# A change to a kernel

A Trainium2 kernel in Tile. Each change is traced through the code before it is run; then its result is given, and at the end why.

## The inputs

From the reference program:

~~~python
D_MODEL = 1024
BATCH = 1
SEQ = 1024
DEPTH = 1
HEAD_DIM = 64
N_Q_HEADS = 8
N_KV_HEADS = 2
WINDOW = 128
ATT_BLOCK = 128
N_BUCKETS = 32
MAX_DISTANCE = 128
REC_HEADS = 4
REC_KEY_DIM = 128
REC_VAL_DIM = 128
REC_CHUNK = 64
D_FF = 2816
PLE_DIM = 256
EPS = 1e-6
ATT_Q_W = N_Q_HEADS * HEAD_DIM
ATT_KV_W = N_KV_HEADS * HEAD_DIM
REC_K_W = REC_HEADS * REC_KEY_DIM
REC_V_W = REC_HEADS * REC_VAL_DIM
IN_W = ATT_Q_W + 2 * ATT_KV_W + 2 * REC_K_W + 2 * REC_V_W + 2 * D_MODEL
kernel_name = "hybrid_swa_hgrn2_macaron_block"
_drawn_inputs = setup_inputs
def setup_inputs(seed: int = 0) -> dict:
    key = jax.random.key(seed)
    ks = jax.random.split(key, 24)
    f32 = jnp.float32
    def nrm(k, shape, scale):
        return jax.random.normal(k, shape, f32) * scale
    def gain(k, shape):
        return 1.0 + 0.05 * jax.random.normal(k, shape, f32)
    return {
        "x": nrm(ks[0], (BATCH, SEQ, D_MODEL), 1.0),
        "p": nrm(ks[1], (DEPTH, BATCH, SEQ, PLE_DIM), 1.0),
        "rel_bias": nrm(ks[2], (N_BUCKETS, N_Q_HEADS), 0.5),
        "lb_param": nrm(ks[3], (DEPTH + 1, REC_K_W), 1.0),
        "norm_ffn1": gain(ks[4], (DEPTH, D_MODEL)),
        "w_ffn1_in": nrm(ks[5], (DEPTH, D_MODEL, 2 * D_FF), D_MODEL ** -0.5),
        "w_ffn1_out": nrm(ks[6], (DEPTH, D_FF, D_MODEL), D_FF ** -0.5),
        "norm_mix": gain(ks[7], (DEPTH, D_MODEL)),
        "w_in": nrm(ks[8], (DEPTH, D_MODEL, IN_W), D_MODEL ** -0.5),
        "attn_sinks": nrm(ks[9], (DEPTH, N_Q_HEADS), 1.0),
        "rec_norm": gain(ks[10], (DEPTH, REC_VAL_DIM)),
        "w_att_proj": nrm(ks[11], (DEPTH, ATT_Q_W, D_MODEL), ATT_Q_W ** -0.5),
        "w_rec_proj": nrm(ks[12], (DEPTH, REC_V_W, D_MODEL), REC_V_W ** -0.5),
        "w_out": nrm(ks[13], (DEPTH, D_MODEL, D_MODEL), D_MODEL ** -0.5),
        "norm_ffn2": gain(ks[14], (DEPTH, D_MODEL)),
        "w_ffn2_in": nrm(ks[15], (DEPTH, D_MODEL, 2 * D_FF), D_MODEL ** -0.5),
        "w_ffn2_out": nrm(ks[16], (DEPTH, D_FF, D_MODEL), D_FF ** -0.5),
        "norm_ple": gain(ks[17], (DEPTH, D_MODEL)),
        "w_ple_gate": nrm(ks[18], (DEPTH, D_MODEL, D_MODEL), D_MODEL ** -0.5),
        "w_ple_proj": nrm(ks[19], (DEPTH, PLE_DIM, D_MODEL), PLE_DIM ** -0.5),
        "norm_final": gain(ks[20], (D_MODEL,)),
    }
def setup_inputs(seed=0):
    import zlib
    import numpy as np
    out = dict(_drawn_inputs(seed))
    spreads = {}
    factors = {'norm_ffn1': 2.678,
     'attn_sinks': 8.0,
     'rec_norm': 3.9,
     'norm_ffn2': 3.284,
     'norm_ple': 54.312,
     'rel_bias': 3.733}
    for name, (base, spread) in spreads.items():
        noise = np.random.default_rng([zlib.crc32(name.encode()), seed]).standard_normal(out[name].shape)
        drawn = base * np.exp(spread * noise) if base else spread * noise
        out[name] = __import__('jax').numpy.asarray(drawn.astype(out[name].dtype))
    for name, factor in factors.items():
        out[name] = (out[name] * factor).astype(out[name].dtype)
    return out
~~~

## The kernel

This version passes the check below. Parts that the changes do not touch are left out, as marked.

~~~python
from contextlib import ExitStack
import concourse.bass as bass
import concourse.tile as tile
from concourse import bass_utils, mybir
from concourse._compat import with_exitstack
F32 = mybir.dt.float32
F32R = mybir.dt.float32r
I32 = mybir.dt.int32
AF = mybir.ActivationFunctionType
ALU = mybir.AluOpType
AX = mybir.AxisListType
P = 128
T = 1024
HB = 512
D = 1024
DC = D // P
DFF = 2816
FC = DFF // P
PLE = 256
EPS = 1e-6
NEG = -1e30
ATT_SCALE = 64 ** -0.5
C_AQ, C_AK, C_AV, C_RQ, C_RF, C_RI, C_RG, C_GA, C_GB = 0, 512, 640, 768, 1280, 1792, 2304, 2816, 3840
NB = T // P
HALVES = (slice(0, HB), slice(HB, T))
R_FFN1, R_MIX, R_FFN2, R_PLE, R_FINAL, R_LB0, R_LB1, R_REC = 0, 8, 16, 24, 32, 40, 44, 48
N_ROWS = 49
class InOrder:
    def __init__(self, tc, engine):
        self.tc, self.engine = tc, engine
    def __getattr__(self, name):
        method = getattr(self.engine, name)
        def call(*args, **kwargs):
            return self.tc.keep_in_program_order(method(*args, **kwargs))
        return call
class Engines:
    def __init__(self, tc):
        self.tensor, self.sync, self.gpsimd = tc.nc.tensor, tc.nc.sync, tc.nc.gpsimd
        self.scalar, self.vector = InOrder(tc, tc.nc.scalar), InOrder(tc, tc.nc.vector)
@with_exitstack
def kernel_body(ctx: ExitStack, tc: tile.TileContext, x, p, rel_bias, lb_param, norm_ffn1, w_ffn1_in,
                      w_ffn1_out, norm_mix, w_in, attn_sinks, rec_norm, w_att_proj, w_rec_proj, w_out,
                      norm_ffn2, w_ffn2_in, w_ffn2_out, norm_ple, w_ple_gate, w_ple_proj, norm_final,
                      c_ident, c_onehot, c_negrow, c_levels, out):
    nc = Engines(tc)
    const = ctx.enter_context(tc.tile_pool(name="const", bufs=1))
    blk_pool = ctx.enter_context(tc.tile_pool(name="blk", bufs=38))
    stage = ctx.enter_context(tc.tile_pool(name="stage", bufs=3))
    wpool = ctx.enter_context(tc.tile_pool(name="wpool", bufs=7))
    scr_pool = ctx.enter_context(tc.tile_pool(name="scr", bufs=5))
    small = ctx.enter_context(tc.tile_pool(name="small", bufs=3))
    psum = ctx.enter_context(tc.tile_pool(name="psum", bufs=8, space=bass.MemoryType.PSUM))
    dram = ctx.enter_context(tc.tile_pool(name="dram", bufs=1, space=bass.MemoryType.DRAM))
    def blk(dt=F32, name="blk"):
        return blk_pool.tile([P, T], dt, name=name, tag="blk")
    def scr(name="scr"):
        return scr_pool.tile([P, HB], F32, name=name, tag="scr")
    def bank():
        return psum.tile([P, HB], F32, name="ps", tag="ps")
    def f32(t):
        return t.bitcast(F32)
    ident = const.tile([P, P], F32, name="ident")
    nc.sync.dma_start(ident, c_ident)
    levels = const.tile([P, 320], I32, name="levels")
    warm = const.tile([P, 1], F32, name="warm")
    nc.vector.memset(warm, 0.0)
    nc.scalar.activation(warm, warm, AF.Silu)
    def split(src, dt_hi, dt_lo, hi_eng=None, lo_eng=None):
        (hi_eng or nc.scalar.copy)(dt_hi, src)
        (lo_eng or nc.vector).tensor_sub(dt_lo, src, f32(dt_hi))
    GROUPS = (6, 6, 5, 5)
    PAIRED = (0, 4, 1, 5, 2, 6, 3, 7)
    PLAIN = 2
    def cols(w, c, n=P, k0=0, kc=DC):
        return w[k0 * P:(k0 + kc) * P, c:c + n].rearrange("(k p) c -> p k c", p=P)
    def load_cols(*a, **kw):
        return lambda raw: nc.sync.dma_start(raw.rearrange("p (k c) -> p k c", c=P), cols(*a, **kw))
    def load_aq(i):
        def load(raw):
            rv = raw.rearrange("p (k j c) -> p k j c", j=2, c=64)
            for j in range(2):
                nc.sync.dma_start(rv[:, :, j, :], cols(w_in[0], C_AQ + (4 * j + i) * 64, 64))
        return load
    def load_att_proj(c):
        def load(raw):
            for j in range(2):
                nc.sync.dma_start(
                    raw[64 * j:64 * j + 64, :].rearrange("p (k c) -> p k c", c=P),
                    w_att_proj[0, 256 * j:256 * j + 256, c * P:(c + 1) * P].rearrange("(k p) c -> p k c", p=64))
        return load
    def plan_ffn(n, w_up, w_down):
        f0 = 0
        for f in range(FC):
            yield f"gate{n}.{f}", DC, load_cols(w_up, f * P)
            yield f"up{n}.{f}", DC, load_cols(w_up, DFF + f * P)
        for gn in GROUPS:
            for c in range(DC):
                yield f"down{n}.{f0}.{c}", gn, load_cols(w_down, c * P, P, f0, gn)
            f0 += gn
    HEAD = (("ri", C_RI), ("rf", C_RF), ("rq", C_RQ), ("rg", C_RG))
    GATES = [f"g{n}{c}" for c in range(DC) for n in "ab"]
    MIX = ["av", "ak", "aq0", "aq1", *GATES[0:3], "aq2", *GATES[3:6], "aq3"]
    MIX += [f"{n}{hh}" for hh in range(4) for n, _ in HEAD] + GATES[6:]
    def plan_mix():
        c0 = {f"{n}{hh}": c + hh * P for hh in range(4) for n, c in HEAD}
        c0.update({f"g{n}{c}": (C_GA, C_GB)["ab".index(n)] + c * P for c in range(DC) for n in "ab"})
        c0.update({"av": C_AV, "ak": C_AK})
        for key in MIX:
            yield key, DC, load_aq(int(key[2])) if key[:2] == "aq" else load_cols(w_in[0], c0[key])
        for c in range(DC):
            yield f"pa{c}", 4, load_att_proj(c)
            yield f"pb{c}", 4, load_cols(w_rec_proj[0], c * P, P, 0, 4)
        for c in PAIRED:
            yield f"out{c}", DC, load_cols(w_out[0], c * P)
    def plan_ple():
        for r in range(2):
            for c in range(DC):
                yield f"ple{r}.{c}", DC, load_cols(w_ple_gate[0], c * P)
    plan = [*plan_ffn(1, w_ffn1_in[0], w_ffn1_out[0]), *plan_mix(), *plan_ffn(2, w_ffn2_in[0], w_ffn2_out[0]),
            *plan_ple()]
    raws, items, where = [], [], {}
    def plain(key):
        return int(key.split(".")[1]) < PLAIN
    for r, (key, _, _) in enumerate(plan):
        if key[:2] != "up" or plain(key):
            where[key] = len(items)
            items.append((r, key[:4] == "gate" and not plain(key)))
    prepared = [{} for _ in items]
    done = [0, 0]
    def load_to(r):
        while len(raws) < min(r, len(plan)):
            i = len(raws)
            raw = stage.tile([P, plan[i][1] * P], F32, name="wraw", tag="wraw")
            plan[i][2](raw)
            raws.append(raw)
    def parts(src, n, lo_eng=None):
        hi = wpool.tile([P, n], F32R, name="whi", tag="w")
        lo = wpool.tile([P, n], F32R, name="wlo", tag="w")
        split(src, hi, lo, lo_eng=lo_eng)
        return [(hi[:, i:i + HB], lo[:, i:i + HB]) for i in range(0, n, HB)] if n == T else (hi, lo)
    def columns_step(i, r):
        load_to(r + 3)
        n = plan[r][1] * P
        hi = wpool.tile([P, n], F32R, name="whi", tag="w")
        lo = wpool.tile([P, n], F32R, name="wlo", tag="w")
        split(raws[r], hi, lo, lo_eng=nc.gpsimd if plan[r][0][:3] == "ple" else None)
        raws[r] = None
        prepared[i]["w"] = hi, lo
    def halves_step(i, r, step):
        w = prepared[i]
        if step == 1:
            load_to(r + 3)
# ... lines 153 to 159 left out
        elif step == 3:
            s = blk(name="wsum")
            nc.vector.tensor_sub(s[:, 0:HB], raws[r][:, 0:HB], raws[r + 1][:, 0:HB])
            nc.vector.tensor_sub(s[:, HB:T], raws[r][:, HB:T], w.pop("s")[:, HB:T])
            w["S3"], w["S4"] = parts(s, T)
            raws[r] = None
            load_to(r + 4)
        else:
            t = wpool.tile([P, T], F32R, name="whl", tag="w")
            split(raws[r + 1][:, HB:T], t[:, 0:HB], t[:, HB:T])
            w["A22"] = t[:, 0:HB], t[:, HB:T]
            raws[r + 1] = None
            load_to(r + 5)
    def ensure(i, step=1):
        while done < [min(i, len(items) - 1), step] and done[0] < len(items):
            k, n = done
            r, halves = items[k]
            if n == (4 if halves else 1):
                if k == len(items) - 1:
                    return
                done[:] = [k + 1, 0]
                continue
            if halves:
                halves_step(k, r, n + 1)
            else:
                columns_step(k, r)
            done[1] = n + 1
    deferred = []
    def flush():
        while deferred:
            deferred.pop(0)()
    def weights(key):
        i = where[key]
        ensure(i)
        ensure(i + 1)
        flush()
        return prepared[i].pop("w")
    def passes(w, k, xs):
        wh = w[0][:, k * P:(k + 1) * P]
        wl = w[1][:, k * P:(k + 1) * P]
        return (wh, xs[k][0]), (wh, xs[k][1]), (wl, xs[k][0])
    side = []
    def side_step():
        if side:
            side[0][0] -= 1
            if side[0][0] == 0:
                side.pop(0)[1]()
    def gemm_steps(w, kc, xs, ps):
        for k in range(kc):
            for n, (wk, xk) in enumerate(passes(w, k, xs)):
                for b in range(2):
                    nc.tensor.matmul(ps[b], wk, xk[:, HALVES[b]], start=(k == 0 and n == 0),
                                     stop=(k == kc - 1 and n == 2))
            side_step()
            yield
    def product7(key, right, post, before={}):
        i = where[key]
        w = prepared[i]
        def step(n):
            for f in before.get(n, ()):
                f()
        def prod(ps, left, rt, first=True):
            wh, wl = w.pop(left)
            for k in range(4):
                xh, xl = right[k][rt]
                ks = slice(k * P, (k + 1) * P)
                for n, (a, b) in enumerate(((wh, xh), (wh, xl), (wl, xh))):
                    nc.tensor.matmul(ps, a[:, ks], b, start=first and k + n == 0, stop=k == 3 and n == 2,
                                     skip_group_check=not first)
                side_step()
        ensure(i, 2)
        step(1)
        a = bank()
        prod(a, "A11", "B11")
        flush()
        ensure(i, 3)
        step(2)
        b = bank()
# ... lines 238 to 244 left out
        nc.vector.tensor_add(u2, b, p1)
        ensure(i, 4)
        step(4)
        prod(a, "A12", "B21", first=False)
        u4 = scr("u4")
        nc.vector.tensor_add(u4, e, u2)
        ensure(i + 1, 1)
        step(5)
        g = bank()
# ... lines 254 to 258 left out
        post.c22(g, u4)
        ensure(i + 1, 2)
        step(7)
        prod(g, "A22", "T4", first=False)
        post.c12(f, u4)
        deferred.append(lambda: post.c21(g, u2))
    class Halves:
        def __init__(self):
            self.x, self.t = {}, {}
        def put(self, k, hi, lo):
            if k:
                h, l = blk(F32R, "xh"), blk(F32R, "xl")
                ts = [(h[:, sl], l[:, sl]) for sl in HALVES]
            else:
                ts = [(t[:, HALVES[0]], t[:, HALVES[1]]) for t in (blk(F32R, "xhl"), blk(F32R, "xhl2"))]
            for b, sl in enumerate(HALVES):
                hi(sl, ts[b][0])
            for b, sl in enumerate(HALVES):
                lo(sl, ts[b][1], f32(ts[b][0]))
                self.t[f"B{k + 1}{b + 1}"] = ts[b]
        def put_x(self, k):
            x = self.x[k]
            self.put(k, lambda sl, hi: nc.scalar.copy(hi, x[:, sl]),
                     lambda sl, lo, hi: nc.vector.tensor_sub(lo, x[:, sl], hi))
        def parts(self, src, a, b):
            hi, lo = blk(F32R, "xh"), blk(F32R, "xl")
            split(src, hi, lo)
            self.t[a], self.t[b] = [(hi[:, sl], lo[:, sl]) for sl in HALVES]
        def sums(self):
            be, bo = self.x.pop(0), self.x.pop(1)
            self.t13, self.t24 = t13, t24 = blk(name="xsum"), blk(name="xsum")
            nc.vector.tensor_sub(t13[:, 0:HB], be[:, HB:T], be[:, 0:HB])
            nc.vector.tensor_sub(t13[:, HB:T], bo[:, HB:T], be[:, HB:T])
            nc.vector.tensor_add(t24[:, 0:HB], t13[:, HB:T], be[:, 0:HB])
            nc.vector.tensor_sub(t24[:, HB:T], bo[:, 0:HB], t24[:, 0:HB])
        def p24(self):
            self.parts(self.t24, "T2", "T4")
            del self.t24
        def p13(self):
            self.parts(self.t13, "T1", "T3")
            del self.t13
        def all(self):
            self.sums()
            self.p24()
            self.p13()
        def __getitem__(self, n):
            return self.t[n]
    def product8(n, f, xt, order, before={}):
        def step(i):
            for a in before.get(i, ()):
                a()
        if f == 0:
            ensure(where[f"up{n}.{f}"])
        ws_ = [weights(f"gate{n}.{f}"), None]
        pg, pu = [bank(), bank()], [bank(), bank()]
        for i, c in enumerate(order):
            step(i)
            xs = [xt[c % 4][f"B{c // 4 + 1}{b + 1}"] for b in range(2)]
            for j, ps in enumerate((pg, pu)):
                if ws_[j] is None:
                    ws_[j] = weights(f"up{n}.{f}")
                wh, wl = (w[:, c * P:(c + 1) * P] for w in ws_[j])
                for m, (w, part) in enumerate(((wh, 0), (wh, 1), (wl, 0))):
                    for b in range(2):
                        nc.tensor.matmul(ps[b], w, xs[b][part], start=i == 0 and m == 0, stop=i == DC - 1 and m == 2)
                side_step()
        step(DC)
        return pg, pu
    def gemm(key, kc, xs):
        w = weights(key)
        ps = [bank(), bank()]
        for _ in gemm_steps(w, kc, xs, ps):
            pass
        return ps
    def sums(acc, nt=NB):
        v = small.tile([P, nt], F32, name="st_v", tag="st_v")
        for t0 in range(0, nt, 4):
            n = min(4, nt - t0)
            ps = bank()
            for t in range(n):
                nc.tensor.transpose(ps[:, t * P:(t + 1) * P], acc[:, (t0 + t) * P:(t0 + t + 1) * P], ident)
            nc.vector.tensor_reduce(v[:, t0:t0 + n], ps[:, 0:n * P].rearrange("p (t q) -> p t q", q=P), AX.X,
                                    ALU.add)
        return v
    def rsqrt_steps(v, n_feat, nt=NB):
        nc.vector.tensor_scalar(v, v, 1.0 / n_feat, EPS, ALU.mult, ALU.add)
        bits = small.tile([P, nt], I32, name="st_b", tag="st_b")
        nc.vector.tensor_scalar(bits, v.bitcast(I32), -0.5, 1597463007.0, ALU.mult, ALU.add)
        r = bits.bitcast(F32)
        nc.vector.tensor_scalar_mul(v, v, -0.5)
        for _ in range(3):
            yield
            r2 = small.tile([P, nt], F32, name="st_r2", tag="st_r2")
            nc.vector.tensor_mul(r2, r, r)
            nc.vector.tensor_mul(r2, r2, v)
            rn = small.tile([P, nt], F32, name="st_r", tag="st_r")
            nc.vector.scalar_tensor_tensor(rn, r2, 1.5, r, ALU.add, ALU.mult)
            r = rn
        return r
    def rsqrt(v, n_feat, nt=NB):
        steps = rsqrt_steps(v, n_feat, nt)
        while True:
            try:
                next(steps)
            except StopIteration as e:
                return e.value
    def stats(acc, n_feat, nt=NB):
        return rsqrt(sums(acc, nt), n_feat, nt)
    def bcast(r, name):
        rb = blk(name=name)
        for b in range(2):
            ps = bank()
            for t in range(4):
                nc.tensor.transpose(ps[:, t * P:(t + 1) * P], r[:, 4 * b + t:4 * b + t + 1].to_broadcast([P, P]),
                                    ident)
            nc.scalar.copy(rb[:, HALVES[b]], ps)
        return rb
    R = {}
    def stats_later(acc, first_at=5, then=3):
        def first():
            R["r"] = stats(acc, D)
        def second():
            R["rstd"] = bcast(R["r"], "rstd")
        R.pop("rstd", None)
        side.extend([[first_at, first], [then, second]])
    def add_square(acc, h, c):
        if c == 0:
            nc.scalar.activation(acc, h, AF.Square)
        else:
            for b, sl in enumerate(HALVES):
                sq = scr("sq")
                nc.scalar.activation(sq, h[:, sl], AF.Square)
                (nc.vector if b and c == DC - 1 else nc.gpsimd).tensor_add(acc[:, sl], acc[:, sl], sq)
    def prep(h, gcol, name):
        hi = blk(F32R, name + "h")
        lo = blk(F32R, name + "l")
        for sl in HALVES:
            nc.scalar.activation(hi[:, sl], h[:, sl], AF.Copy, scale=gcol)
        for sl in HALVES:
            nc.vector.scalar_tensor_tensor(lo[:, sl], h[:, sl], gcol, f32(hi)[:, sl], ALU.mult, ALU.subtract)
        return hi, lo
    rows = const.tile([64, P], F32, name="rows")
    nc.sync.dma_start(rows[R_FFN1:R_FFN1 + DC, :], norm_ffn1.rearrange("o (c q) -> (o c) q", q=P))
    xcol = {}
    for i, c in enumerate(PAIRED):
        xcol[c] = blk(name="xcol")
        nc.sync.dma_start(xcol[c].rearrange("p (t q) -> p t q", q=P),
                          x[0, :, c * P:(c + 1) * P].rearrange("(t p) q -> p t q", p=P))
        if i == 1:
            load_to(2)
    for r0, src in ((R_MIX, norm_mix), (R_FFN2, norm_ffn2), (R_PLE, norm_ple)):
        nc.sync.dma_start(rows[r0:r0 + DC, :], src.rearrange("o (c q) -> (o c) q", q=P))
    nc.sync.dma_start(rows[R_FINAL:R_FINAL + DC, :], norm_final.rearrange("(c q) -> c q", q=P))
    nc.sync.dma_start(rows[R_LB0:R_LB0 + 8, :], lb_param.rearrange("l (c q) -> (l c) q", q=P))
    nc.sync.dma_start(rows[R_REC:R_REC + 1, :], rec_norm)
    nc.sync.dma_start(levels, c_levels)
    rel_t = const.tile([32, 8], F32, name="rel_t")
    nc.sync.dma_start(rel_t, rel_bias)
    onehot = blk(name="onehot")
    nc.sync.dma_start(onehot[0:32, 0:384], c_onehot)
    nc.sync.dma_start(onehot[0:8, 384:768], c_negrow)
    sinks = const.tile([P, 8], F32, name="sinks")
    nc.sync.dma_start(sinks, attn_sinks.to_broadcast([P, 8]))
    pcol = const.tile([P, N_ROWS], F32, name="pcol")
    def gain(r, c):
        return pcol[:, r + c:r + c + 1]
    ps = bank()
    nc.tensor.transpose(ps[:, 0:DC], rows[0:DC, :], ident[0:DC, 0:DC])
    nc.vector.tensor_copy(pcol[:, 0:DC], ps[:, 0:DC])
    hspill = dram.tile([DC, P, T], F32, name="hspill")
    aspill = dram.tile([2, FC, P, T], F32, name="aspill")
    xv = const.tile([P, NB], F32, name="xv")
    xt = [Halves() for _ in range(4)]
    def take_x(c):
        h = blk(name="hT")
        pair, k = xt[c % 4], c // 4
        ps = [bank(), bank()]
        src = xcol.pop(c)
        for b in range(2):
            for t in range(4):
                nc.tensor.transpose(ps[b][:, t * P:(t + 1) * P], src[:, (4 * b + t) * P:(4 * b + t + 1) * P], ident)
        g = gain(R_FFN1, c)
        pair.put(k, lambda sl, hi: nc.scalar.activation(hi, ps[sl.start // HB], AF.Copy, scale=g),
                 lambda sl, lo, hi: nc.vector.scalar_tensor_tensor(lo, ps[sl.start // HB], g, hi, ALU.mult,
                                                                   ALU.subtract))
        for b, sl in enumerate(HALVES):
            nc.scalar.copy(h[:, sl], ps[b])
        pair.x[k] = blk(name="xe")
        nc.vector.tensor_scalar_mul(pair.x[k], h, g)
        nc.sync.dma_start(hspill[c], h)
    xrow = {}
    def load_rows(ts):
        for t in ts:
            xrow[t] = blk(name="xrow")
            nc.sync.dma_start(xrow[t], x[0, t * P:(t + 1) * P, :])
    def squares(ts):
        for t in ts:
            r = xrow.pop(t)
            nc.scalar.activation(r, r, AF.Square, accum_out=xv[:, t:t + 1])
    def first_rstd():
        R["rstd"] = bcast(rsqrt(xv, D), "rstd")
    def first_units(xt):
        us = [Gated(1, f) for f in range(2)]
        take_x(0)
        take_x(4)
        before = {i: [lambda c=PAIRED[i + 1]: take_x(c)] for i in range(1, 7)}
        before[4].append(xt[0].sums)
        before[5].append(xt[0].p24)
        before[6].append(xt[0].p13)
        us[0].keep(*product8(1, 0, xt, PAIRED, before))
        us[1].keep(*product8(1, 1, xt, PAIRED, {
            0: [xt[1].sums, xt[1].p24], 1: [xt[1].p13], 2: [xt[2].sums, xt[2].p24], 4: [xt[2].p13],
            5: [xt[3].sums, xt[3].p24], 7: [lambda: ensure(where["gate1.2"], 2)]}))
        return {
            2: {1: [lambda: load_rows((0, 1))], 2: [xt[3].p13, lambda: load_rows((2, 3)), lambda: squares((0, 1))],
                3: [lambda: load_rows((4, 5)), lambda: squares((2, 3))],
                4: [lambda: load_rows((6, 7)), lambda: squares((4, 5))], 5: [lambda: squares((6, 7)), first_rstd]},
            3: {4: [us[0].rest], 6: [us[1].rest]}}
    def small_params():
        ps = bank()
        nc.tensor.transpose(ps[:, 0:N_ROWS], rows[0:N_ROWS, :], ident[0:N_ROWS, 0:N_ROWS])
        nc.vector.tensor_copy(pcol[:, DC:], ps[:, DC:N_ROWS])
    lb = const.tile([P, 4], F32, name="lb")
    lb1 = const.tile([P, 4], F32, name="lb1")
    reld = dram.tile([8, P * 384], F32, name="reld")
    def parameters():
        small_params()
        ps = bank()
        nc.tensor.matmul(ps[0:8, 0:384], rel_t, onehot[0:32, 0:384], start=True, stop=True)
        relrow = small.tile([8, 384], F32, name="relrow", bufs=1)
        nc.vector.tensor_add(relrow, ps[0:8, 0:384], onehot[0:8, 384:768])
        nc.sync.dma_start(reld.rearrange("h (r k) -> h r k", k=384),
                            relrow.rearrange("h (o k) -> h o k", o=1).to_broadcast([8, P, 384]))
        lbm = small.tile([P, 4], F32, name="lbm", bufs=1)
        nc.vector.tensor_max(lbm, pcol[:, R_LB0:R_LB0 + 4], pcol[:, R_LB1:R_LB1 + 4])
        lbe = small.tile([P, 2, 4], F32, name="lbe", bufs=1)
        for j, r in enumerate((R_LB0, R_LB1)):
            nc.vector.tensor_sub(lbe[:, j, :], pcol[:, r:r + 4], lbm)
        nc.scalar.activation(lbe, lbe, AF.Exp)
        lbs = small.tile([P, 4], F32, name="lbs", bufs=1)
        nc.vector.tensor_add(lbs, lbe[:, 0, :], lbe[:, 1, :])
        nc.vector.reciprocal(lbs, lbs)
        nc.vector.tensor_mul(lb, lbe[:, 0, :], lbs)
        nc.vector.tensor_scalar(lb1, lb, -1.0, 1.0, ALU.mult, ALU.add)
    side.append([40, parameters])
    class Gated:
        def __init__(self, n, f):
            self.n, self.f = n, f
            self.g, self.u = blk(name="a"), blk(name="u")
        def silu(self, sl):
            nc.scalar.activation(self.g[:, sl], self.g[:, sl], AF.Silu)
        def keep(self, pg, pu):
            for b, sl in enumerate(HALVES):
                nc.scalar.copy(self.g[:, sl], pg[b])
            for b, sl in enumerate(HALVES):
                nc.scalar.copy(self.u[:, sl], pu[b])
        def rest(self):
            nc.vector.tensor_mul(self.g, self.g, R["rstd"])
            nc.scalar.activation(self.g, self.g, AF.Silu)
            self.out()
        def all(self, pg, pu):
            for b, sl in enumerate(HALVES):
                nc.vector.tensor_mul(self.g[:, sl], pg[b], R["rstd"][:, sl])
                self.silu(sl)
            for b, sl in enumerate(HALVES):
                nc.vector.tensor_copy(self.u[:, sl], pu[b])
            self.out()
        def out(self):
            nc.gpsimd.tensor_mul(self.u, self.u, R["rstd"])
            nc.gpsimd.tensor_mul(self.g, self.g, self.u)
            nc.sync.dma_start(aspill[self.n - 1, self.f], self.g)
        def c11(self, a):
            sl = HALVES[0]
            nc.vector.tensor_mul(self.g[:, sl], a, R["rstd"][:, sl])
            self.silu(sl)
        def c22(self, g, u4):
            nc.vector.tensor_add(self.u[:, HALVES[1]], g, u4)
        def c12(self, f, u4):
            sl = HALVES[1]
            nc.vector.tensor_add(self.g[:, sl], f, u4)
            nc.vector.tensor_mul(self.g[:, sl], self.g[:, sl], R["rstd"][:, sl])
            self.silu(sl)
        def c21(self, g, u2):
            nc.vector.tensor_add(self.u[:, HALVES[0]], g, u2)
            self.out()
    def swiglu(n, xt, next_row, after, first):
        araw, gs = {}, {}
        def fetch(f):
            araw[f] = blk(name="araw")
            nc.sync.dma_start(araw[f], aspill[n - 1, f])
        def part(f):
            gs[f] = split_blk(araw.pop(f), "g")
        last = {3: [lambda: fetch(0), lambda: fetch(1)], 6: [lambda: part(0), lambda: fetch(2), lambda: fetch(3)],
                7: [lambda: part(1), lambda: fetch(4)]}
        before = {**first(xt), FC - 1: last}
        for f in range(PLAIN, FC):
            product7(f"gate{n}.{f}", xt, Gated(n, f), before.get(f, {}))
        hT = []
        nxt = []
# ... lines 558 to 561 left out
        for c in range(DC):
            h = blk(name="hT")
            nc.sync.dma_start(h, hspill[c])
            hT.append(h)
        f0 = 0
        for gi, gn in enumerate(GROUPS):
            final = gi == len(GROUPS) - 1
            def down(c, ps, final=final):
                for b, sl in enumerate(HALVES):
                    nc.vector.scalar_tensor_tensor(hT[c][:, sl], ps[b], 0.5, hT[c][:, sl], ALU.mult, ALU.add)
                if final:
                    nxt.append(prep(hT[c], gain(next_row, c), "xg"))
                    add_square(acc, hT[c], c)
                    after(c, hT[c])
# ... lines 576 to 578 left out
            for c in range(DC):
                if not final and c == 0:
                    fetch(f1)
                ps = gemm(f"down{n}.{f0}.{c}", gn, [gs[f] for f in range(f0, f1)])
                deferred.append(lambda c=c, ps=ps, down=down: down(c, ps))
                if not final and c < GROUPS[gi + 1]:
                    if c + 1 < GROUPS[gi + 1]:
                        fetch(f1 + c + 1)
# ... lines 587 to 591 left out
    def split_blk(src, name):
        hi, lo = blk(F32R, name + "h"), blk(F32R, name + "l")
        for sl in HALVES:
            split(src[:, sl], hi[:, sl], lo[:, sl])
        return hi, lo
    def spill(c, h):
        nc.sync.dma_start(hspill[c], h)
    _, xg, acc = swiglu(1, xt, R_MIX, spill, first_units)
    stats_later(acc)
    tasks = {}
    queue = []
    def proj_task(key):
        w = weights(key)
        ps = [bank(), bank()]
        yield from gemm_steps(w, DC, xg, ps)
        deferred.append(lambda: projected(key, ps))
    def projected(key, ps):
        if key in GATES:
            j, c = "ab".index(key[1]), int(key[2:])
            for b, sl in enumerate(HALVES):
                o = scr("gl")
                nc.vector.tensor_mul(o, ps[b], R["rstd"][:, sl])
                nc.sync.dma_start(gspill[j, c, :, sl], o)
        elif key[:2] in ("aq", "ak"):
            o = [[blk(F32R, key) for _ in range(1 if key[1] == "q" else 2)] for _ in range(2)]
            for b, sl in enumerate(HALVES):
                t = scr("qk")
                nc.vector.tensor_mul(t, ps[b], R["rstd"][:, sl])
                for j in range(2):
                    (stack_q if key[1] == "q" else stack_k)(t, o[j], j, sl)
            tasks[key] = o
        else:
            o = blk(name=key)
            for b, sl in enumerate(HALVES):
                nc.vector.tensor_mul(o[:, sl], ps[b], R["rstd"][:, sl])
            tasks[key] = o
    def rows_of(j):
        return slice(64 * j, 64 * j + 64), slice(64 - 64 * j, 128 - 64 * j)
    def stack_q(t, o, j, sl):
        own, other = rows_of(j)
        nc.scalar.copy(o[0][own, sl], t[own, :])
        nc.vector.tensor_sub(o[0][other, sl], t[own, :], f32(o[0])[own, sl])
    def stack_k(t, o, j, sl):
        own, other = rows_of(j)
        nc.scalar.copy(o[0][own, sl], t[own, :])
        nc.scalar.copy(o[0][other, sl], t[own, :])
        nc.vector.tensor_sub(o[1][own, sl], t[own, :], f32(o[0])[own, sl])
        nc.vector.tensor_sub(o[1][other, sl], t[own, :], f32(o[0])[own, sl])
    def pump(n):
        while n and queue:
            try:
                next(queue[0])
                n -= 1
            except StopIteration:
                queue.pop(0)
    def need(name):
        while name not in tasks:
            if not queue:
                flush()
            pump(1)
        return tasks.pop(name)
    def to_tok(src, name):
        o = blk(name=name)
        for b in range(2):
            ps = bank()
            for t in range(4):
                c = 4 * b + t
                nc.tensor.transpose(ps[:, t * P:(t + 1) * P], src[:, c * P:(c + 1) * P], ident)
            nc.scalar.copy(o[:, HALVES[b]], ps)
        return o
    gspill = dram.tile([2, DC, P, T], F32, name="gspill")
    queue += [proj_task(key) for key in MIX]
    bias = [blk(name="bias") for _ in range(2)]
    for j in range(2):
        src = bass.AP(reld.tensor, reld.offset + j * 4 * P * 384 + 127, [[383, P], [P * 384, 4], [1, 256]])
        nc.sync.dma_start(bias[j].rearrange("p (h k) -> p h k", k=256), src)
    avT = need("av")
# ... lines 669 to 672 left out
    def attention(i, u, q, dst):
# ... lines 674 to 676 left out
        for j in range(2):
# ... lines 678 to 693 left out
            else:
                nc.vector.scalar_tensor_tensor(
                    sv[:, j], pv, ATT_SCALE, bj.rearrange("p (o k) -> p o k", o=1).to_broadcast([P, 2, 256]),
                    ALU.mult, ALU.add)
        sink = sinks[:, i:i + 5:4].rearrange("p (j o) -> p j o", o=1).to_broadcast([P, 2, 2])
        m4 = small.tile([P, 2, 2], F32, name="m4", tag="m4")
        nc.vector.tensor_reduce(m4, sv, AX.X, ALU.max)
        nc.vector.tensor_max(m4, m4, sink)
        d4 = small.tile([P, 2, 2], F32, name="d4", tag="d4")
        nc.vector.tensor_sub(d4, sink, m4)
        nm4 = small.tile([P, 2, 2], F32, name="nm4", tag="nm4")
        nc.vector.tensor_scalar_mul(nm4, m4, -1.0)
        den = small.tile([P, 2, 2], F32, name="den", tag="den")
# ... lines 707 to 713 left out
        nc.vector.tensor_tensor(
            out=s.rearrange("p (a k) -> p a k", k=256), in0=s.rearrange("p (a k) -> p a k", k=256),
            in1=den.rearrange("p j (n o) -> p (j n) o", o=1).to_broadcast([P, 4, 256]), op=ALU.mult)
        yield
        sts = []
        for j in range(2):
            pt = bank()
            for a in range(4):
                if n0 == 0 and a == 0:
                    continue
                nc.tensor.transpose(pt[:, a * P:(a + 1) * P], s[:, (4 * j + a) * P:(4 * j + a + 1) * P], ident)
            a0 = P if n0 == 0 else 0
            st = scr("pT")
            nc.scalar.copy(st[:, a0:], pt[:, a0:])
            sts.append(st)
        yield
        po = bank()
# ... lines 731 to 743 left out
    for step in range(16 + 2):
        if step < 16:
            i, u = divmod(step, 4)
            if u == 0:
                q = aq.pop(0) if i == 0 else need(f"aq{i}")
                o = blk(name="att")
                outs.append(o)
            units.append(attention(i, u, q, o))
            next(units[step])
            pump(2)
# ... lines 754 to 756 left out
        if step >= 2:
            next(units[step - 2], None)
            pump(2)
    def hgrn(hh):
# ... lines 761 to 773 left out
        at = blk(name="at")
        for b in range(2):
# ... lines 776 to 779 left out
            nc.vector.tensor_tensor(
                out=at[:, HALVES[b]].rearrange("p (c t) -> p c t", t=P), in0=ps.rearrange("p (c t) -> p c t", t=P),
                in1=ident.rearrange("p (o t) -> p o t", o=1).to_broadcast([P, 4, P]), op=ALU.mult)
        def upper(x, b):
            return x.rearrange("p (n x b) -> p n x b", x=2, b=b)[:, :, 1, :]
        def fold(x, b, side, factor):
            n = T // b // 2
            v = x.rearrange("p (n x b) -> p n x b", x=2, b=b)[:, :, side, :]
            w = factor[:, 0:2 * n].rearrange("p (n x) -> p n x", x=2)[:, :, 1 - side:2 - side]
            (nc.gpsimd if side else nc.vector).tensor_tensor(out=v, in0=v, in1=w.to_broadcast([P, n, b]), op=ALU.mult)
        def double(factor, n):
            fn = decays[:, T - 2 * n:T - n]
            v = factor[:, 0:2 * n].rearrange("p (n x) -> p n x", x=2)
            nc.vector.tensor_tensor(out=fn.rearrange("p (n x) -> p n x", x=1), in0=v[:, :, 0:1],
                                    in1=v[:, :, 1:2], op=ALU.mult)
            return fn
        def folds(*bs):
            for b in bs:
                fold(k, b, 0, F[b])
        def place(ps_, level, sub, j, c0, nc_, b):
            rows_ = slice(64 * j, 64 * j + 64) if sub else slice(0, P)
            width = 64 if sub else P
            dst = at[rows_, c0 * P:(c0 + nc_) * P].rearrange("p (c t) -> p c t", t=P)
            dst = dst[:, :, width * j:width * j + width].rearrange("p c (n x b) -> p c n x b", x=2, b=b)[:, :, :, 1, :]
            n = width // b // 2
            m0, m1 = level
            nc.vector.copy_predicated(
                dst, levels[rows_, m0:m1].rearrange("p (o n b) -> p o n b", o=1, b=b)
                .to_broadcast([64 if sub else P, nc_, n, b]),
                ps_.rearrange("p c (n b) -> p c n b", b=b))
        decays = blk(name="decays")
# ... lines 811 to 813 left out
        F = {1: f}
# ... lines 815 to 824 left out
        def two_levels(b):
            tiles = [blk(name="q48") for _ in range(2)]
            F[2 * b] = double(F[b], T // b // 2)
            def part(i, g):
                return tiles[i][:, 0:768].rearrange("p (s g u) -> p s g u", g=3, u=32)[:, :, g, :]
# ... lines 830 to 834 left out
            for i, sl in enumerate(HALVES):
                u = upper(q[:, sl], 2 * b).rearrange("p (s n) b -> p s n b", s=8)
                nc.scalar.copy(part(i, 1).rearrange("p s (n b) -> p s n b", b=2 * b), u)
                nc.gpsimd.tensor_tensor(
                    out=part(i, 2).rearrange("p s (n b) -> p s n b", b=2 * b), in0=u,
                    in1=near[:, 8 * i:8 * i + 8].to_broadcast([P, 8, 16 // b, 2 * b]), op=ALU.mult)
            fold(q, 2 * b, 1, F[2 * b])
            F[4 * b] = double(F[2 * b], T // b // 4)
# ... lines 843 to 845 left out
        for b in range(2):
            ps = bank()
            for t in range(4):
                c = 4 * b + t
                nc.tensor.matmul(ps[:, t * P:(t + 1) * P], k[:, c * P:(c + 1) * P], q12[:, c * P:(c + 1) * P],
                                 start=True, stop=True)
            pvs.append(ps.rearrange("p (c g u) -> p c g u", g=2, u=64))
        folds(2)
        for b, pv in enumerate(pvs):
# ... lines 855 to 857 left out
        def weigh(b, tiles, m0):
            pvs = []
            for i in range(2):
                ps = bank()
                for t in range(4):
                    for j in range(2):
                        c0 = (4 * i + t) * P + 64 * j
                        nc.tensor.matmul(ps[64 * j:64 * j + 64, t * P:t * P + 96], k[:, c0:c0 + 64],
                                         tiles[i][:, (2 * t + j) * 96:(2 * t + j + 1) * 96], start=True, stop=True)
                pvs.append(ps.rearrange("p (c u) -> p c u", u=P))
            folds(b, 2 * b)
            for i, pv in enumerate(pvs):
# ... lines 870 to 891 left out
        S = blk(name="S")
# ... lines 893 to 919 left out
        yield
        rr = bcast(r, "rrstd")
        nc.gpsimd.tensor_mul(rg, rg, rr)
        nc.vector.scalar_tensor_tensor(o, o, gain(R_REC, 0), rg, ALU.mult, ALU.mult)
        recs.append(o)
    recs = []
    for hh in range(4):
# ... lines 927 to 932 left out
    def load_gates(c):
        g = [blk(name="gate") for _ in range(2)]
        for j in range(2):
            nc.sync.dma_start(g[j], gspill[j, c])
        return g
    flush()
    ms = []
    gts = [load_gates(0), load_gates(1)]
    def merge(pa, pb, g):
# ... lines 942 to 951 left out
        for b, sl in enumerate(HALVES):
            nc.vector.tensor_sub(ml[:, sl], ga[:, sl], f32(mh)[:, sl])
        ms.append((mh, ml))
    for c in range(DC):
        if c + 2 < DC:
            gts.append(load_gates(c + 2))
        pa = gemm(f"pa{c}", 4, atts)
        pb = gemm(f"pb{c}", 4, recs)
        deferred.append(lambda a=(pa, pb, gts[c]): merge(*a))
    acc = blk(name="accm")
    xt = [Halves() for _ in range(4)]
    def residual(c, h, ps):
        for b, sl in enumerate(HALVES):
            nc.vector.tensor_add(h[:, sl], ps[b], h[:, sl])
        pair, k = xt[c % 4], c // 4
        e = pair.x[k] = blk(name="xe")
        nc.scalar.activation(e, h, AF.Copy, scale=gain(R_FFN2, c))
        add_square(acc, h, PAIRED.index(c))
        nc.sync.dma_start(hspill[c], h)
        if c != 6:
            pair.put_x(k)
    for c in PAIRED:
        h = blk(name="hT")
        nc.sync.dma_start(h, hspill[c])
        ps = gemm(f"out{c}", DC, ms)
        deferred.append(lambda a=(c, h, ps): residual(*a))
    flush()
    side.extend([[1, lambda: R.update(r=stats(acc, D))], [4, lambda: R.update(rstd=bcast(R["r"], "rstd"))]])
    def second_units(xt):
        order = (0, 4, 1, 5, 2, 3, 7, 6)
        us = [Gated(2, f) for f in range(2)]
        ps = product8(2, 0, xt, order, {
            0: [lambda: xt[2].put_x(1)], 2: [xt[0].sums, xt[0].p24], 4: [xt[0].p13], 5: [xt[1].sums], 7: [xt[1].p24]})
        us[0].all(*ps)
        ps = product8(2, 1, xt, order, {
            0: [xt[1].p13], 1: [xt[2].sums, xt[2].p24], 2: [xt[2].p13], 3: [xt[3].sums, xt[3].p24],
            5: [xt[3].p13], 7: [lambda: ensure(where["gate2.2"], 2)]})
        us[1].all(*ps)
        return {}
    hT, xg, acc = swiglu(2, xt, R_PLE, lambda c, h: None, second_units)
    stats_later(acc, 9, 6)
    stats_later(acc, 9, 6)
# ... lines 994 to 1001 left out
    def embed():
        for k in range(2):
            wps.append(split_blk(wpraw[k], "wp"))
        for j in range(2):
            ph, pl = blk(F32R, "ph"), blk(F32R, "pl")
            for b, sl in enumerate(HALVES):
                ps = bank()
                for t in range(4):
                    nc.tensor.transpose(ps[:, t * P:(t + 1) * P],
                                        prow[j][:, (4 * b + t) * P:(4 * b + t + 1) * P], ident)
                split(ps, ph[:, sl], pl[:, sl])
            pt.append((ph, pl))
    def product(w, kc, xs, sl):
        ps = bank()[:, 0:sl.stop - sl.start]
        for k in range(kc):
            for n, (wk, xk) in enumerate(passes(w, k, xs)):
                nc.tensor.matmul(ps, wk, xk[:, sl], start=(k == 0 and n == 0), stop=(k == kc - 1 and n == 2))
            side_step()
        return ps
    def turn(c, t0, n, hg):
        ps = bank()
        for t in range(n):
            nc.tensor.transpose(ps[:, t * P:(t + 1) * P], hg[:, t * P:(t + 1) * P], ident)
        for t in range(n):
            (nc.scalar.copy if t % 2 else nc.vector.tensor_copy)(
                orow[t0 + t][c // 4][:, c % 4 * P:(c % 4 + 1) * P], ps[:, t * P:(t + 1) * P])
    def final(t0, n, acc):
        v = sums(acc, n)
        yield
        r = yield from rsqrt_steps(v, D, n)
        for t in range(n):
            yield
            o = orow.pop(t0 + t)
            nc.scalar.activation(o[0], o[0], AF.Copy, scale=r[:, t:t + 1])
            nc.vector.tensor_scalar_mul(o[1], o[1], r[:, t:t + 1])
            for b, sl in enumerate(HALVES):
                nc.sync.dma_start(out[0, (t0 + t) * P:(t0 + t + 1) * P, sl], o[b])
    class Unit:
        def __init__(self, c, t0, n, acc, key, fetch):
            self.c, self.t0, self.n, self.acc, self.key, self.fetch = c, t0, n, acc, key, fetch
            self.sl, self.width = slice(t0 * P, (t0 + n) * P), n * P
        def gate(self):
            if self.key not in ws:
                ws[self.key] = weights(self.key)
            self.pg = product(ws[self.key], DC, xg, self.sl)
        def proj(self):
            c = self.c
            self.pp = bank()[:, 0:self.width]
            for k in range(2):
                for i, (j, m) in enumerate(((0, 0), (0, 1), (1, 0))):
                    nc.tensor.matmul(self.pp, wps[k][j][:, c * P:(c + 1) * P], pt[k][m][:, self.sl],
                                     start=(k + i == 0), stop=(k + i == 3))
        def add(self, meanwhile=lambda: None):
            c, acc = self.c, self.acc
            h = hT[c][:, self.sl]
            g = scr("g")[:, 0:self.width]
            nc.vector.tensor_mul(g, self.pg, R["rstd"][:, self.sl])
            nc.scalar.activation(g, g, AF.Sigmoid)
            meanwhile()
# ... lines 1061 to 1075 left out
        def end(self):
            if self.c == 0:
                for t in range(self.n):
                    if self.t0:
                        orow[self.t0 + t] = [hT[2 * (self.t0 - 4 + t) + b][:, 0:HB] for b in range(2)]
                    else:
                        o = blk(name="orow")
                        orow[t] = [o[:, sl] for sl in HALVES]
            turn(self.c, self.t0, self.n, self.hg)
            if self.c == DC - 1:
                finals.append(final(self.t0, self.n, self.acc))
    ws = {}
    us = []
# ... lines 1089 to 1097 left out
    def finish(wait=False):
        for f in finals:
            for _ in f:
                if not wait:
                    break
# ... lines 1103 to 1124 left out
_INS = ['x', 'p', 'rel_bias', 'lb_param', 'norm_ffn1', 'w_ffn1_in', 'w_ffn1_out', 'norm_mix', 'w_in',
# ... lines 1126 to 1135 left out
    onehot = ((np.arange(32)[:, None] == bucket[None, :]) & valid[None, :]).astype(np.float32)
# ... lines 1137 to 1139 left out
    def mask(width, b, low):
        u = np.arange(width).reshape(-1, 2, b)[:, 1, :].reshape(-1)[None, :]
        lev.append(((s % width) // (2 * b) == u // (2 * b)) & low)
# ... lines 1143 to 1150 left out
def kernel(**inputs):
# ... lines 1152 to 1158 left out
    for name, a in [(n, inputs[n]) for n in _INS] + _constants():
        a = _np.ascontiguousarray(a)
        arrays[f"in_{name}_dram"] = a
        args.append(nc.dram_tensor(f"in_{name}_dram", a.shape, _mybir.dt.from_np(a.dtype),
                                   kind="ExternalInput").ap())
    args.append(nc.dram_tensor("out_0_dram", (1, T, D), F32, kind="ExternalOutput").ap())
# ... lines 1165 to 1169 left out
~~~

## The check

Each version is built for the chip and then run in the instruction-level simulator with its race detector on. The run must end, and the outputs must be finite and agree with the reference within bounds. A version can fail by a data race, a semaphore race, a deadlock, NaN or inf, wrong values, a read of memory that it has not written, or a refusal by the build. The simulator fills memory that was never written with NaN and refuses most reads of bytes that still belong to an earlier tile. Tile gives a tile its slot at its first write; tiles of one tag take their slots in the order in which the code first writes them, while other ready work may be reordered; a deadlock over slots is found when the kernel is built. The race detector takes semaphore waits and drains, with what follows from them, as order. Queue order serves between TensorE's matmuls and transposes, except in the row-tile case below; on another engine it does not order a compute instruction's write after an earlier compute instruction's read, whatever the distance. It also counts as data races, when nothing orders them, two engines on one PSUM bank and 32-partition quadrant, reads included; two matmuls from different row tiles of one tiling mode into one bank and quadrant; and two Pool instructions in which different Q7 cores both read or both write the same 16 partitions, the cores being counted from each operand's start partition. A wait on an engine's compute instruction covers its earlier compute instructions. Most reads of SBUF or PSUM bytes last written under another tensor's name are refused, padding included.

## Change 1, to the kernel above

~~~diff
--- before.py
+++ after.py
@@ -307,21 +307,23 @@
         def step(i):
             for a in before.get(i, ()):
                 a()
-        if f == 0:
-            ensure(where[f"up{n}.{f}"])
-        ws_ = [weights(f"gate{n}.{f}"), None]
+        i = where[f"gate{n}.{f}"]
+        ensure(i)
+        ensure(i + 1)
+        flush()
+        ws_ = [prepared[i + j].pop("w") for j in range(2)]
         pg, pu = [bank(), bank()], [bank(), bank()]
         for i, c in enumerate(order):
             step(i)
             xs = [xt[c % 4][f"B{c // 4 + 1}{b + 1}"] for b in range(2)]
             for j, ps in enumerate((pg, pu)):
-                if ws_[j] is None:
-                    ws_[j] = weights(f"up{n}.{f}")
                 wh, wl = (w[:, c * P:(c + 1) * P] for w in ws_[j])
                 for m, (w, part) in enumerate(((wh, 0), (wh, 1), (wl, 0))):
                     for b in range(2):
                         nc.tensor.matmul(ps[b], w, xs[b][part], start=i == 0 and m == 0, stop=i == DC - 1 and m == 2)
                 side_step()
+            if i >= DC - 2:
+                ensure(where[f"gate{n}.{f}"] + i - DC + 4)
         step(DC)
         return pg, pu
     def gemm(key, kc, xs):
@@ -411,12 +413,8 @@
     nc.sync.dma_start(rows[R_FINAL:R_FINAL + DC, :], norm_final.rearrange("(c q) -> c q", q=P))
     nc.sync.dma_start(rows[R_LB0:R_LB0 + 8, :], lb_param.rearrange("l (c q) -> (l c) q", q=P))
     nc.sync.dma_start(rows[R_REC:R_REC + 1, :], rec_norm)
-    nc.sync.dma_start(levels, c_levels)
     rel_t = const.tile([32, 8], F32, name="rel_t")
     nc.sync.dma_start(rel_t, rel_bias)
-    onehot = blk(name="onehot")
-    nc.sync.dma_start(onehot[0:32, 0:384], c_onehot)
-    nc.sync.dma_start(onehot[0:8, 384:768], c_negrow)
     sinks = const.tile([P, 8], F32, name="sinks")
     nc.sync.dma_start(sinks, attn_sinks.to_broadcast([P, 8]))
     pcol = const.tile([P, N_ROWS], F32, name="pcol")
@@ -455,8 +453,10 @@
         for t in ts:
             r = xrow.pop(t)
             nc.scalar.activation(r, r, AF.Square, accum_out=xv[:, t:t + 1])
+    def first_r():
+        R["r"] = rsqrt(xv, D)
     def first_rstd():
-        R["rstd"] = bcast(rsqrt(xv, D), "rstd")
+        R["rstd"] = bcast(R["r"], "rstd")
     def first_units(xt):
         us = [Gated(1, f) for f in range(2)]
         take_x(0)
@@ -467,12 +467,12 @@
         before[6].append(xt[0].p13)
         us[0].keep(*product8(1, 0, xt, PAIRED, before))
         us[1].keep(*product8(1, 1, xt, PAIRED, {
-            0: [xt[1].sums, xt[1].p24], 1: [xt[1].p13], 2: [xt[2].sums, xt[2].p24], 4: [xt[2].p13],
-            5: [xt[3].sums, xt[3].p24], 7: [lambda: ensure(where["gate1.2"], 2)]}))
+            0: [xt[1].sums, xt[1].p24], 1: [xt[1].p13], 2: [xt[2].sums, xt[2].p24, lambda: load_rows((0, 1))],
+            4: [xt[2].p13, lambda: squares((0, 1)), lambda: load_rows((2, 3))], 5: [xt[3].sums, xt[3].p24],
+            6: [lambda: squares((2, 3)), lambda: load_rows((4, 5))], 7: [lambda: ensure(where["gate1.2"], 2)]}))
         return {
-            2: {1: [lambda: load_rows((0, 1))], 2: [xt[3].p13, lambda: load_rows((2, 3)), lambda: squares((0, 1))],
-                3: [lambda: load_rows((4, 5)), lambda: squares((2, 3))],
-                4: [lambda: load_rows((6, 7)), lambda: squares((4, 5))], 5: [lambda: squares((6, 7)), first_rstd]},
+            2: {1: [lambda: squares((4, 5)), lambda: load_rows((6, 7)), xt[3].p13],
+                3: [lambda: squares((6, 7)), first_r], 5: [first_rstd]},
             3: {4: [us[0].rest], 6: [us[1].rest]}}
     def small_params():
         ps = bank()
@@ -481,14 +481,22 @@
     lb = const.tile([P, 4], F32, name="lb")
     lb1 = const.tile([P, 4], F32, name="lb1")
     reld = dram.tile([8, P * 384], F32, name="reld")
+    rel1 = dram.tile([8, 384], F32, name="rel1")
+    onehots = []
+    def load_onehot():
+        nc.sync.dma_start(levels, c_levels)
+        onehot = blk(name="onehot")
+        nc.sync.dma_start(onehot[0:32, 0:384], c_onehot)
+        nc.sync.dma_start(onehot[0:8, 384:768], c_negrow)
+        onehots.append(onehot)
     def parameters():
         small_params()
         ps = bank()
+        onehot = onehots.pop()
         nc.tensor.matmul(ps[0:8, 0:384], rel_t, onehot[0:32, 0:384], start=True, stop=True)
         relrow = small.tile([8, 384], F32, name="relrow", bufs=1)
         nc.vector.tensor_add(relrow, ps[0:8, 0:384], onehot[0:8, 384:768])
-        nc.sync.dma_start(reld.rearrange("h (r k) -> h r k", k=384),
-                            relrow.rearrange("h (o k) -> h o k", o=1).to_broadcast([8, P, 384]))
+        nc.sync.dma_start(rel1, relrow)
         lbm = small.tile([P, 4], F32, name="lbm", bufs=1)
         nc.vector.tensor_max(lbm, pcol[:, R_LB0:R_LB0 + 4], pcol[:, R_LB1:R_LB1 + 4])
         lbe = small.tile([P, 2, 4], F32, name="lbe", bufs=1)
@@ -500,7 +508,11 @@
         nc.vector.reciprocal(lbs, lbs)
         nc.vector.tensor_mul(lb, lbe[:, 0, :], lbs)
         nc.vector.tensor_scalar(lb1, lb, -1.0, 1.0, ALU.mult, ALU.add)
-    side.append([40, parameters])
+    def spread():
+        for h in range(8):
+            nc.sync.dma_start(reld[h:h + 1, :].rearrange("h (r k) -> (h r) k", k=384),
+                              rel1[h:h + 1, :].to_broadcast([P, 384]))
+    side.extend([[200, load_onehot], [28, parameters], [28, spread]])
     class Gated:
         def __init__(self, n, f):
             self.n, self.f = n, f
~~~

### Trace

**Step 1. The hunks in order.**
- `product8`: both weights are taken at the start through `ensure(i)`, `ensure(i + 1)`, `flush()`. After matmul groups i = 6 and i = 7 comes `ensure(where[...] + i - DC + 4)`. This touches tags `w` (7 slots), `wraw` (3) and the `done` cursor.
- Setup: the loads of `levels` and `onehot` leave the start of the kernel.
- `first_r` is split from `first_rstd` (tag `st_r`, 3 slots).
- `first_units`: `load_rows` and `squares` move earlier (tag `blk`, 38 slots).
- New DRAM tile `rel1`, new `load_onehot`, and `parameters` writes `rel1`.
- `spread` fills `reld`; the side counts become 200, 28, 28.

**Step 2. Row squares and rstd.** Are all eight `xv` columns written before `rsqrt`? Rows 0,1 are squared at f=1 step 4 and rows 2,3 at step 6. Rows 4,5 follow at f=2 step 1, and 6,7 at step 3 just before `first_r`. Each `load_rows` precedes its `squares`. `first_rstd` stays at step 5 of f=2, where it was before. No other statistic takes `st_r` between. Closed by `3: [lambda: squares((6, 7)), first_r]`.

**Step 3. The blk slots.** At f=1 step 5 the live tiles are 16 x parts, 12 T parts of pairs 0 to 2, 2 gated tiles of unit 0, `xe` of pair 3 (2), and 2 rows: 34. `sums` takes 2 before it frees 2, so the peak is 36; `p24` then peaks at 36 too. Every `xhl2` tile (B12) has its last printed reader in the f=1 matmuls, so some are already free. Against 38 this fits, as far as printed tiles go.

**Step 4. Side tasks.** `product8` makes 16 side steps per call, so 32. A `product7` makes 7 × 4 = 28. `load_onehot` fires at 200 = 32 + 6·28, the end of f=7; `parameters` at 228, `spread` at 256. The stage has 592 such steps before its down products, so all are met before `stats_later`. `pcol[:, DC:]` is first needed inside `parameters` itself, after `small_params`, and by `prep` with R_MIX later. `onehots.pop()` finds the tile appended 28 steps earlier.

**Step 5. rel1 and reld.** `rel1` is [8, 384], written from `relrow`, read one row at a time into [128, 384]. `reld[h:h+1, :]` rearranged is [128, 384], the same shape. The source step of 0 is a legal broadcast. The bias reads come much later. `hgrn`'s `levels` is loaded by then. Closed by the tile dependencies on `rel1` and `reld`.

**Step 6. The weight cursor in f=0.** Items are 0 gate1.0, 1 up1.0, 2 gate1.1, 3 up1.1 (columns), 4 gate1.2 and 5 gate1.3 (halves; their `up` keys are skipped since `plain` is false). `ensure(0)` and `ensure(1)` take 4 `w` tiles. After i=6, `ensure(2)` takes 2, making 6. After i=7, `ensure(3)` asks for 2 more, 8 in all. The last readers of items 0 and 1 are the i=7 matmuls, already issued and independent of that split, so slots return. No cycle.

**Step 7. The weight cursor in f=1.** `where["gate1.1"]` is 2. After i=6 the call is `ensure(2 + 6 - 8 + 4)` = `ensure(4)`: `halves_step` 1 of gate1.2. `step(7)` runs `ensure(where["gate1.2"], 2)`, giving done = [4, 2]. After i=7 the call is `ensure(5)`, with step 1. The loop tests [4, 2] < [5, 1], true, so step 3 runs. Then [4, 3] runs step 4. [4, 4] becomes [5, 0], and step 1 of gate1.3 runs. The old code stopped at item 4 here, through `weights("up1.1")` with `ensure(i + 1)`. So all of gate1.2 and the start of gate1.3 are now prepared before `product7` for gate1.2 exists.

**Step 8. How many `w` tiles is that?** Printed step 3 takes 2 through `parts(s, T)` (S3, S4), and step 4 takes 1 (`whl`). Steps 1 and 2 are partly left out, but `product7` pops `A11` after `ensure(i, 2)` and `A12` later, and the form of `parts` gives 2 tiles for each pair of operands: A11/A12 and S1/S2. That makes 7, exactly `bufs=7`. Step 1 of gate1.3 needs tiles 8 and 9. In its usual place, `ensure(i + 1, 1)`, it follows `prod(a, "A12", "B21", first=False)`, which is what frees the A11/A12 pair.

**Step 9. Can a slot come free anyway, by reordering?** The gate1.1 and up1.1 tiles do come free after i=7 and serve the first seven. For the eighth, some gate1.2 tile must be finished with. The split for gate1.3 is `nc.scalar.copy` followed by `nc.vector.tensor_sub`, both wrapped by `InOrder`, so every later ScalarE and VectorE instruction stays behind them. Behind them are:
- `us[1].keep`, all scalar copies;
- `xt[3].p13` at f=2 step 1, which makes T1 and T3 of pair 3;
- the vector `tensor_add(u2, b, p1)` and the evacuations `post.c22` and `post.c12`.

The tiles of gate1.2 in turn:
- S1/S2 and S3/S4: their products with T1 and T3 run over k = 0..3, and k = 3 needs `right[3]` from `p13`. Blocked.
- A11/A12: A12 accumulates into bank `a` after A11's product. The code that yields `p1` is left out; `u2 = b + p1` is formed before A12 is added, so `p1` has to be read from `a` first by ScalarE or VectorE (GpSimd cannot access PSUM). Blocked.
- `whl` (A22): it accumulates into `g` after `post.c22(g, u4)` has read `g`, a VectorE add behind the blocked split. Blocked.

TensorE moving ahead does not help, since each of these tiles still has a product that waits for data or for a read on those two engines. The circle is: gate1.3 hi copy → a `w` slot → products of gate1.2 → `p13` and evacuations → gate1.3 hi copy.

**Step 10. The second feed-forward.** `product8(2, 1, ...)` runs the same `ensure` to gate2.3, with `xt[3].p13` before it at step 5. The evacuation side of the circle is there too, but not the `p13` side.

**Step 11. Weighing.** The relocated loads, the row squares and the DRAM relay close. The `ensure` after i = 7 in f = 1 demands 9 tiles from 7 slots, with every release ordered behind the demand. It does not depend on timing. The only unseen part is the exact tile count of the omitted halves steps and the source of `p1`, both tightly implied. The forecast is a slot deadlock, found when the kernel is built.

Verdict before the run: it deadlocks (chance of passing: 7 in 100).

### Result

The version deadlocked.

~~~text
DeadlockException: Deadlock detected!
Tile whi_630 (needed by I-632, InstTensorCopy from kernel.py::34) is waiting for a slot of tag 'w' of pool 'wpool' (bufs=7); all of that tag's slots are held by whi_593, whi_600, whi_619, whl_625, wlo_594, wlo_601, wlo_620.
Tile wraw_818 (needed by I-819, InstDMACopy from kernel.py::77) is waiting for a slot of tag 'wraw' (without tag= or offset=, a tile's tag is its name) of pool 'stage' (bufs=3); all of that tag's slots are held by wraw_591, wraw_623, wraw_628.
If the tiles on a line above must be live at the same time, raise bufs= for their tag or give some of them another tag.
  line 1177, in kernel: with _tile.TileContext(nc) as tc:
~~~

## Trying a fix

Steps 7 to 9 found this. `whi_630` is the gate1.3 demand; its tag `w` has seven holders, `whi_593` to `whl_625`, all of gate1.2. The `wraw_818` line follows from it. The added `ensure` must not pass gate1.2.

~~~diff
--- before.py
+++ after.py
@@ -324,5 +324,5 @@
                 side_step()
             if i >= DC - 2:
-                ensure(where[f"gate{n}.{f}"] + i - DC + 4)
+                ensure(min(where[f"gate{n}.{f}"] + i - DC + 4, where[f"gate{n}.{PLAIN}"]))
         step(DC)
         return pg, pu
~~~

In f=0 the calls stay at the next unit's two items. In f=1 both stop at gate1.2; after i = 7 the cursor [4, 2] is already past [4, 1], so nothing is added, and `product7` starts where it did before the change. The same cap serves gate2.2. The moved rows peak near 36 or 37 of 38 `blk` slots, with omitted `wsum` tiles likely among them. That count and the relocated `reld` relay, never yet run, are the remaining risk. Chance of passing: 85 in 100.

The patched version passed the check.

The pass confirms that no slot circle is left in either feed-forward, since a slot deadlock is found when the kernel is built. The rest of the pass holds for the simulator only, since the patched version was not run on a chip. The cap cures the fault and adds no order. It gives up preparing the rest of gate1.2 and the start of gate1.3 before `product7`. The forecast's `blk` peak rests partly on left-out lines; the pass shows only that the slots suffice. No run tested the moved loads or the relay alone.

## Why change 1 failed

The rule that decides is that tiles of one tag are first written in code order, and a write that finds no free slot waits for the last use of a tile that holds one. The rule is Tile's; the order of the uses comes from the code and `InOrder`.

Before the change, `weights("up1.1")` and `step(7)` took the cursor no further than step 2 of gate1.2. `product7` asked for each later step between its products, so the uses that free slots came first in the code.

On a chip. The build stops while the instructions are being ordered, so no program exists and nothing reaches a chip.

The trace in hindsight. The forecast was right. Step 7 decided it by running the cursor from [4, 2] through [5, 0] to gate1.3, and step 8 by counting seven tiles for gate1.2. The count of two tiles for each of steps 1 and 2 rested on left-out lines; the seven held names bear it out. Step 9's pairing of S1 to S4 with T1 and T3, and its account of `p1`, also rested on left-out lines; the result confirms that none of the seven came free, not each reason. The second feed-forward (step 10) has no result of its own; the cap in the patched version stops that cursor at gate2.2 as well.

To carry over. When a change calls a weight-preparation cursor earlier, run the cursor to its new stop and count the tiles of the tag against `bufs`. Then check whether the uses that free them need work that stays in program order behind the waiting write.
